# A change to a kernel

A Trainium2 kernel in raw Bass. Each change is traced through the code before it is run; then its result is given, and at the end why.

## The inputs

From the reference program:

~~~python
D_MODEL = 1024
BATCH = 1
SEQ = 512
DEPTH = 2
CHUNK = 64
Q_BLOCK = 128
PLE_DIM = 256
MIX_WIDTH = D_MODEL // 2
POOL_WINDOWS = (2, 4, 8, 16)
POOL_GROUPS = len(POOL_WINDOWS)
POOL_GROUP_DIM = MIX_WIDTH // POOL_GROUPS
CONV_WIDTH = 3
ATTN_HEADS = 4
ATTN_HEAD_DIM = MIX_WIDTH // (2 * ATTN_HEADS)
ATTN_V_DIM = 2 * ATTN_HEAD_DIM
ATTN_QK_WIDTH = ATTN_HEADS * 2 * ATTN_HEAD_DIM
ATTN_V_WIDTH = ATTN_HEADS * ATTN_V_DIM
N_BRANCHES = 3
D_IN = 4 * MIX_WIDTH + 2 * ATTN_QK_WIDTH + ATTN_V_WIDTH + N_BRANCHES * D_MODEL
D_FF = 4 * D_MODEL
EPS = 1e-6
NEG_INF = -1e30
GRID_W = 64
CTX_LEN = 256
N_EVEN = (DEPTH + 1) // 2
N_ODD = DEPTH // 2
N_MOD = 6
D_FF_2 = 4 * D_MODEL
HEAD_DIM = D_MODEL // 16
MLA_HEADS = 8
MLA_NOPE = HEAD_DIM
MLA_ROPE = HEAD_DIM // 2
MLA_V = HEAD_DIM
MLA_Q_LORA = 3 * D_MODEL // 8
MLA_KV_LORA = D_MODEL // 4
GQA_HEADS = 8
GQA_KV_HEADS = 2
GQA_DIM = HEAD_DIM
ATTN_IN = sum(ATTN_PARTS)
MIX_WIDTH_2 = MLA_HEADS * MLA_V + GQA_HEADS * GQA_DIM
def setup_inputs(seed=0):
    out = dict(first_inputs(seed))
    for name, value in second_inputs(seed + 1).items():
        if name != "x":
            out[name + "_2"] = value
    return out
def setup_inputs(seed=0):
    import zlib
    import numpy as np
    out = dict(_drawn_inputs(seed))
    spreads = {}
    factors = {'lam_q1': 4.707,
     'lam_q2': 3.337,
     'norm_ple_g': 3.513,
     'ctx_2': 7.004,
     'norm2_g_2': 8.0,
     'a_q_a_g_2': 8.0,
     'a_w_q_b_2': 5.865,
     'a_kv_a_g_2': 8.0,
     'a_q_norm_g_2': 33.458,
     'a_k_norm_g_2': 32.538,
     'h_f_freq_2': 25.332,
     'final_g_2': 2.736,
     'h_w_in_2': 3.159,
     'h_conv_w_2': 3.365,
     'h_conv_b_2': 8.0,
     'h_f_w1_2': 3.28,
     'h_f_w2_2': 3.31,
     'h_f_b2_2': 3.405,
     'h_f_w3_2': 3.234,
     'h_f_b3_2': 7.055,
     'h_f_w4_2': 3.024,
     'h_skip_2': 8.0,
     'h_w_out_2': 3.19}
    for name, (base, spread) in spreads.items():
        noise = np.random.default_rng([zlib.crc32(name.encode()), seed]).standard_normal(out[name].shape)
        drawn = base * np.exp(spread * noise) if base else spread * noise
        out[name] = jnp.asarray(drawn.astype(out[name].dtype))
    for name, factor in factors.items():
        out[name] = (out[name] * factor).astype(out[name].dtype)
    return out
~~~

## The kernel

This version passes the check below. Parts that the changes do not touch are left out, as marked.

~~~python
import math
from contextlib import ExitStack
import numpy as np
import concourse.bass as bass
from concourse import mybir
F32 = mybir.dt.float32
FR = mybir.dt.float32r
ALU = mybir.AluOpType
ACT = mybir.ActivationFunctionType
AXX = mybir.AxisListType.X
S = 512
D = 1024
NC = 256
# ... lines 14 to 19 stand in the diff
    out = []
    for l in range(2):
        out += [("norm_mix_g", l, "t", 8), ("pool_scale", l, "t", 4), ("conv_w", l, "j", 12),
                ("q_norm_g", l, "dup", 1), ("k_norm_g", l, "dup", 1),
                ("lam_q1", l, "pad", 1), ("lam_q2", l, "pad", 1), ("lam_k1", l, "pad", 1), ("lam_k2", l, "pad", 1),
                ("sub_norm_g", l, "t", 1), ("norm_mlp_g", l, "t", 8), ("norm_ple_g", l, "t", 8),
                ("b_mod_2", l, "t", 48), ("norm1_g_2", l, "t", 8), ("norm2_g_2", l, "t", 8)]
    out += [("a_q_a_g_2", 0, "t", 3), ("a_kv_a_g_2", 0, "t", 2),
            ("a_q_norm_g_2", 0, "dup", 1), ("a_k_norm_g_2", 0, "dup", 1),
            ("h_conv_w_2", 0, "j", 72), ("h_conv_b_2", 0, "t", 24),
            ("h_f_b1_2", 0, "pad", 1), ("h_f_b2_2", 0, "pad", 1), ("h_f_b3_2", 0, "dup", 1),
            ("h_f_freq_2", 0, "jdup", 3), ("h_skip_2", 0, "j", 16), ("final_g_2", None, "t", 8)]
    return out
def param_columns():
    at, n = {}, 0
    for name, l, _, k in param_layout():
        at[(name, l)] = n
        n += k
    return at, n
def constants():
    c = {}
    c["ident"] = np.eye(128)
    c["ones"] = np.ones((128, 128))
    bd = np.zeros((128, 128))
    bd[:64, :64] = 1
    bd[64:, 64:] = 1
    c["bd"] = bd
    def rot(n, groups, nf):
# ... lines 48 to 62 left out
def tables():
    t = np.arange(S)
# ... lines 65 to 72 left out
    M = [np.concatenate([np.full((64, S), x), table(f, 8)], 0) for f, x in ((np.cos, 1.0), (np.sin, 0.0))]
    M = [np.concatenate([m, np.zeros((32, S))], 0) for m in M]
    k = np.arange(S) + 0.5
    ang = 2.0 * np.pi * np.outer(t, k) / 1024.0
    w = TWO_PI * t.astype(np.float32) / S
    tn = (t.astype(np.float32) / np.float32(S)).astype(np.float32)
    bands = np.linspace(1e-4, 7, 8, dtype=np.float32)
    fw = (np.float32(TWO_PI) * t.astype(np.float32) / np.float32(S)).astype(np.float32)[:, None] * bands[None]
# ... lines 81 to 84 left out
    deltas = np.abs(np.linspace(lo, hi, D, dtype=np.float32))
    window = np.exp((-tn[:, None] * deltas[None]).astype(np.float32).astype(np.float64))
    out = {"ropeG": np.concatenate(G, 1), "ropeM": np.concatenate(M, 1),
           "C": np.cos(ang), "S": np.sin(ang), "CT": np.cos(ang).T / 512.0, "ST": np.sin(ang).T / 512.0,
           "window": window}
    order = np.concatenate([t[0::2], t[1::2]])
    for n in ("C", "S"):
        out[n] = out[n][order, :256]
    for n in ("CT", "ST"):
        out[n] = out[n][:256, order]
    out["window"] = window[order]
    feats = feats[order]
    out = {k: np.ascontiguousarray(v.astype(np.float32)) for k, v in out.items()}
    f = feats.astype(np.float32)
    fh = (f.view(np.uint32) & np.uint32(0xFFFFF000)).view(np.float32)
    parts = [x.reshape(4, 128, 17).transpose(1, 0, 2).reshape(128, 68) for x in (f, fh, f - fh)]
    out["feats"] = np.concatenate(parts, 1)
    return out
def loads():
    out = []
    def load(tag, done, *pieces, split=True):
        p = max(x[2] for x in pieces)
        n = sum(x[-1] for x in pieces)
        out.append((tag, pieces, p, n, split, done))
    def piece(name, l, r0, kt, c0, nc, p=128):
        return (name, l, p, r0, kt, c0, nc, kt * nc)
    def mlp(M, l, up, down):
# ... lines 112 to 121 stand in the diff
        for j in range(2):
            load(("v", l, j), ("sum", ("v", l, j, 3)), piece("w_in", l, 0, 8, 3072 + 256 * j, 256))
        for name, c0 in (("pa", 0), ("cx", 512), ("cc", 1536)):
            for j in range(2):
                load((name, l, j), ("sum", (name, l, 2 * j + 1)), piece("w_in", l, 0, 8, c0 + 256 * j, 256))
        load(("pw", l), ("sum", ("pw", l, 3)), *[piece("pool_w", (l, g), 0, 1, 0, 128) for g in range(4)], split=False)
        for j in range(2):
            load(("cb", l, j), ("sum", ("cb", l, 2 * j + 1)), piece("w_in", l, 0, 8, 1024 + 256 * j, 256))
        for f in range(12):
            br, j = divmod(f, 4)
            load(("g", l, br, j), ("sum", ("g", l, br, 2 * j + 1)), piece("w_in", l, 0, 8, 3584 + 1024 * br + 256 * j, 256))
            if br < 2:
                load(("bo", l, br, j), ("sum", ("bo", l, br, 2 * j + 1)),
                     piece(("w_pool_out", "w_conv_out")[br], l, 0, 4, 256 * j, 256))
        for j in range(4):
            load(("ao", l, j), ("sum", ("ao", l, 2 * j + 1)), piece("w_attn_out", l, 0, 4, 256 * j, 256))
        for j in range(4):
            load(("wo", l, j), ("sum", ("wo", l, 2 * j + 1)), piece("w_o", l, 0, 8, 256 * j, 256))
        mlp(l, l, "w_up", "w_down")
        for j in range(4):
            load(("pg", l, j), ("sum", ("pg", l, 2 * j + 1)), piece("w_ple_gate", l, 0, 8, 256 * j, 256))
            if j % 2 == 0:
                load(("pj", l, j), ("pj_lo", (l, j)), piece("w_ple_proj", l, 0, 2, 256 * j, 512), split=False)
    A, B = "a_w_in_2", "a_w_kv_b_2"
    load(("kv",), ("sum", ("kv", 1, 1)), piece(A, 0, 0, 8, 384, 256))
    load(("gk",), ("sum", ("kr", 1)), *[piece(A, 0, k * 128, 1, a, n) for k in range(8)
                                        for a, n in ((1184, 128), (1184, 64), (640, 32), (1184, 32))])
    load(("cq",), ("sum", ("cq", 1)), piece(A, 0, 0, 8, 0, 256))
    for j in range(2):
        load(("gq", j), ("sum", ("gq", 2 * j + 1)), piece(A, 0, 0, 8, 672 + 256 * j, 256))
    load(("gv",), ("sum", ("gv", 5)), *[piece(A, 0, k * 128, 1, a, 128) for k in range(8) for a in (256, 1312)])
    load(("vm",), ("sum", ("vm", 5)), *[piece(B, 0, 128 * k, 1, 128 * h + 64, 64) for k in range(2) for h in range(8)])
    for h in range(8):
        load(("hd", h), ("sum", ("hq", h)), piece("a_w_q_b_2", 0, 0, 3, 96 * h, 96), piece(B, 0, 0, 2, 128 * h, 128))
    for j in range(4):
        load(("aw", j), ("sum", ("aw", 2 * j + 1)), piece("a_w_out_2", 0, 0, 8, 256 * j, 256))
    mlp(2, 0, "mlp_w1_2", "mlp_w2_2")
    for j in range(12):
        load(("hw", j), ("sum", ("hw", j, 1)), piece("h_w_in_2", 0, 0, 8, 256 * ((j + 8) % 12), 256))
        if j == 3:
            load(("ct",), ("sum", ("iv", 3, 1, 3)), *[(n, None, 128, 128 * f, 1, 0, 512, 512) for f in range(2) for n in ("CT", "ST")],
                 split="own")
    for j in range(4):
        load(("ho", j), ("sum", ("ho", 2 * j + 1)), piece("h_w_out_2", 0, 0, 8, 256 * j, 256))
# ... lines 166 to 174 left out
class Book:
    def __init__(self):
        self.value, self.count, self.owner, self.bank, self.place = {}, {}, {}, {}, {}
        self.counted = False
class Lane:
# ... lines 180 to 185 left out
    def then_inc(self, sem, key, by=1):
        at = SHARED.get(sem, sem)
        if self.eng is None:
# ... lines 189 to 196 left out
    def wait_ge(self, sem, key):
        if self.eng is None:
            return
        n, at = self.book.value[sem, key], SHARED.get(sem, sem)
        if self.held.get(at, 0) < n:
            self.eng.wait_ge(self.sems[at], n)
            self.held[at] = n
    def settle(self):
        if self.sig is None:
# ... lines 206 to 216 left out
    def tensor_scalar(self, out, a, s1, s2, op0, op1=None):
        if op1 is None:
# ... lines 219 to 226 left out
    def reciprocal(self, out, in_):
        return self.put(self.eng and self.eng.reciprocal(out, in_))
    def reduce_max(self, out, in_):
        return self.put(self.eng and self.eng.reduce_max(out, in_, AXX))
    def dma_start(self, out, in_):
        return self.put(self.eng and self.eng.dma_start(out, in_))
class Turns:
    def __init__(self, places, *held):
        self.places, self.n = list(places), 0
        self.free = [held for _ in self.places]
    def take(self, lane, *freed):
        i = self.n % len(self.places)
        for e in self.free[i]:
            lane.wait_ge(*e)
        self.free[i] = freed
        self.n += 1
        return self.places[i]
def allocate(nc, ctx):
    _, NP = param_columns()
    def sb(name, shape, dt=F32):
        return ctx.enter_context(nc.sbuf_tensor(name, shape, dt))
    def twice(name, other, shape):
        first = nc.sbuf_tensor(name, shape, F32)
        plain = first.__enter__()
        first.__exit__(None, None, None)
        return plain, sb(other, [shape[0], math.prod(shape[1:])], FR)
    FA, FB = twice("FA", "FB", [128, 14336])
# ... lines 254 to 261 stand in the diff
        MC=sb("MC", [128, 32]), XS=sb("XS", [128, 32]), SH=sb("SH", [128, 8, 2], FR),
        PS=ctx.enter_context(nc.psum_tensor("PS", [128, 8 * 512], F32)))
VM, KG, GV, GQ, KM, QM, PT, TM = 0, 3072, 4608, 5376, 7424, 8960, 9984, 13056
TG = QM
LQ, LK, LV, LM, LG = 0, 2048, 4096, 6144, 10240
SB, JUNK, MB = 1024, 3072, 4096
X1, CS, VV, XX = 0, 4096, 8192, 12288
TAPS, HID, W4S, KS, QR, W4, TAP1, FEAT = 0, 2048, 3072, 8192, 12288, 13312, 14080, 8192
MUL, ADD, SUB, MAX = ALU.mult, ALU.add, ALU.subtract, ALU.max
BLOCKS1 = [(h, q) for h in range(4) for q in range(4)]
FILL_AT = {n: i for i, n in enumerate([n for n in range(16) if n % 4][:11])}
BLOCKS2 = [(h, q) for h in range(16) for q in range(4)]
STEPS = [(0, 0), (0, 1), (1, 0), (1, 1)]
CHUNKS2 = [(s, 2, q, j) for q in range(4) for s in ("up", "dn") for j in range(4)]
HIDDEN_AT = {1 + n: n for n in range(3)}
TAPS_AT = {6 + 5 * s + t4: (s, t4) for s in range(4) for t4 in range(4)}
SPECTRA_AT = {7 + 5 * s + t4: (s, t4) for s in range(4) for t4 in range(4)}
WEIGHTS_AT = {5 + 5 * s: s for s in range(4)}
def build(nc, aps, bufs, ctx, plan, offset):
    at, _ = param_columns()
    Hs, UH, UL, raw, wh, wl, RH, RL, FA, SC, PB, PR, CO, ST, MOD, MC, XS, SH, PS = (bufs[n] for n in (
        "Hs", "UH", "UL", "raw", "wh", "wl", "RH", "RL", "FA", "SC", "PB", "PR", "CO", "ST", "MOD", "MC", "XS", "SH", "PS"))
    FB, HB = bufs["FB"], bufs["HB"]
    wall = aps["wall"]
    book = Book()
    index = {x[0]: i for i, x in enumerate(plan)}
    halves_of = [i for i, x in enumerate(plan) if x[4]]
    ring = [i for i in halves_of if plan[i][4] is True]
    place = {i: s for s, i in enumerate(ring)}
    def before(i):
        return place[i] if i in place else place[next(x for x in ring if x > i)]
# ... lines 293 to 299 left out
        return PR[0:p, c:c + 1]
    def ps(key, n=512, p=128, o=0):
        b = book.bank[key] if book.counted else 0
        return PS[0:p, 512 * b + o:512 * b + o + n]
    def fa(o, n, p=128):
        return FA[0:p, o:o + n]
    def fat(o, k, n=512):
        return FA[:, o + k * n:o + (k + 1) * n]
    def sc(i, a=16, b=528, p=128):
        return SC[0:p, i, a:b]
    def scr(key, a=16, b=528, p=128):
        return sc(book.place[key] if book.counted else 0, a, b, p)
    def U(k):
        return (UH[:, k, :], UL[:, k, :])
    def R(k):
        return (RH[:, k, :], RL[:, k, :])
    UHf, ULf = UH[:, :, :].rearrange("p a b -> p (a b)"), UL[:, :, :].rearrange("p a b -> p (a b)")
    RHf, RLf = RH[:, :, :].rearrange("p a b -> p (a b)"), RL[:, :, :].rearrange("p a b -> p (a b)")
    def pairf(o, n):
        return (RHf[:, o:o + n], RLf[:, o:o + n])
    def C(k):
        return pairf(2048 + NC * k, NC)
    def whole(tag):
        i = index[tag]
        return raw[0:plan[i][2], (i % RAWS) * RAWN:(i % RAWS) * RAWN + plan[i][3]]
    def pair(tag, o, n=128):
        if tag == ("cs",):
            return FB[:, CS + o:CS + o + n], FB[:, CS + 2048 + o:CS + 2048 + o + n]
# ... lines 328 to 334 stand in the diff
    Z, T = [PB[:, 1024:1536], SSQ, sc(2), sc(3)], [PB[:, 0:512], PB[:, 512:1024]]
    NST = ST[:, 7, 0:4]
    LATE, TWICE, SHIFTED, IN_U = (1, 2, 4, 5), (0, 3, 7, 8, 9), (7, 8, 9), (0, 3, 6, 9)
    def X(n, k):
        return U(k) if n in IN_U else R(k)
    def hid(M, k):
        return R(k) if M == 3 else U(k)
    def taps(x):
        return FB[:, TAPS + 512 * x:TAPS + 512 * x + 512], FB[:, TAPS + 1024 + 512 * x:TAPS + 1536 + 512 * x]
    def spectrum(f, x):
        return fa(KS + 2048 * f + 512 * x, 512), fa(KS + 2048 * f + 1024 + 512 * x, 512)
    def conv_tile(k):
        return fat(X1, k % 8) if k < 16 else fat(VV, k - 16)
    def by_parity(k):
        return fat(VV, k).rearrange("p (a two) -> p two a", two=2)
    def window(s, t4):
        return PB[:, 512 + 512 * (t4 % 2):1024 + 512 * (t4 % 2)]
    def root(s):
        return MC[:, 16 + 4 * s:20 + 4 * s]
    def rstd(n):
        return fa(KM, 512) if n in (2, 5) else SSQ
    def gain(n, k):
        return col(*mix_norm(n), k) if n < 6 else MC[:, k:k + 1]
    def proj(o, n):
        return UHf[:, 2048 + o:2048 + o + n], ULf[:, 2048 + o:2048 + o + n]
    lam = [(XS[:, 16 + 6 * l + 4:16 + 6 * l + 5], XS[:, 16 + 6 * l + 5:16 + 6 * l + 6]) for l in range(2)]
    lam_init = [0.8 - 0.6 * math.exp(-0.3 * l) for l in range(2)]
    def u_made(n, k):
# ... lines 363 to 393 left out
    def tensor_program(p):
# ... lines 395 to 426 left out
        def first_x(tag, keys, frees, n):
# ... lines 428 to 435 left out
            for k in range(8):
# ... lines 437 to 449 left out
                elif k == 2:
                    square_sums(n)
                elif k == 5:
# ... lines 453 to 481 left out
        def filters(c):
# ... lines 483 to 496 left out
            if c in SPECTRA_AT:
                s, t4 = SPECTRA_AT[c]
                par = t4 // 2
                p.wait_ge("w_lo", ("cs",))
                for f in range(2):
                    for x in range(2):
# ... lines 503 to 506 left out
                        three(ps(key), pair(("cs",), 1024 * x + 256 * t4 + 128 * f), taps(x), t4 % 2 == 0, t4 % 2 == 1)
# ... lines 508 to 526 left out
                    p.matmul(ps(key), FB[0:64, HID + 512 + 128 * t4:HID + 640 + 128 * t4], w[0:64], False, True).then_inc("sum", key)
# ... lines 528 to 544 left out
        def layer(l):
# ... lines 546 to 573 left out
            p.wait_ge("raw%d" % (index["pw", l] % RAWS), ("pw", l))
# ... lines 575 to 616 left out
            def fill(f, head=None):
# ... lines 618 to 620 left out
                for m in range(2):
# ... lines 622 to 624 left out
                    if head == 3 and m == 0:
                        for k, (w, x, _) in enumerate(items):
# ... lines 627 to 629 left out
                            elif k == 7:
# ... lines 631 to 633 left out
                    if m == 0 and head is not None:
# ... lines 635 to 694 left out
        def both(tag, key, o, stride=256):
            p.wait_ge("w_lo", tag)
            take(key + (0,), ("a_in", key + (0,)))
            group(key + (0,), ps(key + (0,), NC), [(pair(tag, stride * k + o), C(k), [("c_lo", k)]) for k in range(8)])
# ... lines 699 to 712 left out
        def second_attention():
# ... lines 714 to 763 left out
            for t in range(6):
# ... lines 765 to 767 left out
                for k in range(8):
                    if t < 2:
                        h, lo = C(k)
# ... lines 771 to 787 left out
            def head(h, part):
# ... lines 789 to 795 left out
                elif part == 1:
# ... lines 797 to 881 left out
        def hyena():
            low, high = range(4), range(4, 8)
            def chunk(j):
                tag = ("hw", j)
# ... lines 886 to 888 left out
                else:
                    from_x(tag, keys, [[("hw", (j, m))] for m in range(2)], 8, of=low)
# ... lines 891 to 900 left out
            def spectra(s, f):
                p.wait_ge("w_lo", ("cs",))
                for x in range(2):
                    for par in range(2):
                        key = ("sv", s, f, 2 * x + par)
                        take(key, ("z1", (s, f)), of=high)
                        group(key, ps(key), [(pair(("cs",), 1024 * x + 256 * k + 128 * f), U(k), [("sg_lo", (s, k))])
# ... lines 908 to 956 left out
            chunk(9)
            spectra(3, 0)
            inverse(2, 1)
            chunk(10)
            chunk(11)
            spectra(3, 1)
            inverse(3, 0)
            for j in range(2):
                out_part(j, range(4))
            inverse(3, 1, of=high)
            for j in range(2):
                out_part(j, range(4, 8))
            for j in range(2, 4):
                p.wait_ge("w_lo", ("ho", j))
                for m in range(2):
                    key = ("ho", 2 * j + m)
                    take(key, ("h_ho", 2 * j + m))
                    group(key, ps(key), [(pair(("ho", j), 256 * k + 128 * m), R(k), [("ym_lo", k)]) for k in range(8)])
        lambdas()
        for l in range(2):
            layer(l)
        second_attention()
        mlp(2, 7)
        hyena()
        mlp(3, 9)
        square_sums(10)
        spread(10)
# ... lines 984 to 991 stand in the diff
                if t == ("cs",):
                    a.wait_ge("sum", ("bv", 63))
# ... lines 994 to 1001 stand in the diff
            if n == 0:
                a.wait_ge("ld_par", 0)
            else:
                a.wait_ge("sum", X_LAST[n] if n != 3 or k < 4 else ("pr", 0, 7))
            if n == 7:
                a.wait_ge("sum", ("hq", 7))
            if n >= 7:
                a.wait_ge("gain", n)
            a.activation(X(n, k)[0], Hs[:, k, :], ACT.Copy, scale=gain(n, k)).then_inc("e_hi", (n, k))
        def stream(n, k):
            a.wait_ge(*h_made(n, k))
            if n in LATE or (n in TWICE and (n != 3 or k < 4)):
                early_hi(n, k)
            if k == 0 and n:
                if n in (2, 5):
                    a.wait_ge("r_x", (n // 3, 3, 7))
                elif n in (3, 6):
                    a.wait_ge("sum", ("ms", n - 1))
                else:
                    a.wait_ge("u_w", (n - 1, 7))
                if n in (1, 4):
                    a.wait_ge("sum", ("tr", n // 3, 15))
                if n == 7:
                    a.wait_ge("sum", ("bt", 63, 1))
                a.activation(SSQ, Hs[:, 0, :], ACT.Square).then_inc("h_sq", (n, 0))
                return
            if n:
# ... lines 1029 to 1031 left out
            s = book.place["sq", n, k] = two.take(a, freed)
# ... lines 1033 to 1036 left out
        def norm_hi(n, second=None, shift=None):
            for k in range(8):
                if k == 6 and second:
                    w_hi(second)
# ... lines 1041 to 1043 left out
                elif k < 7:
                    a.wait_ge("early", (n, k))
                else:
                    a.wait_ge("sum", {0: ("qk", 0, 1), 3: ("qk", 1, 1), 7: ("up", 2, 0, 1), 8: ("hw", 0, 1), 9: ("up", 3, 0, 1)}[n])
                if shift is None:
# ... lines 1049 to 1056 left out
        def filters(c):
# ... lines 1058 to 1085 left out
            if c in TAPS_AT:
                s, t4 = TAPS_AT[c]
                before = (s, t4 - 1) if t4 else (s - 1, 3)
                a.wait_ge("f_tap", (s, t4, 1))
                if before[0] < 0:
                    a.wait_ge("r_lo", (2, 0, 1))
                else:
                    a.wait_ge("f_ssq", before)
                    a.wait_ge("sum", ("fs",) + before)
# ... lines 1095 to 1102 left out
        def mlp(M, n):
            for q in range(4):
                for j in range(4):
                    w_hi(("up", M, q, j))
                    for k in (2 * j, 2 * j + 1):
# ... lines 1108 to 1112 left out
                        else:
# ... lines 1114 to 1118 left out
                            else:
                                a.wait_ge("sum", ("up", M, q, k))
                                s = book.place["relu", M, q, k] = two.take(a, ("r_lo", (M, q, k)))
# ... lines 1122 to 1134 left out
                for j in range(4):
                    w_hi(("dn", M, q, j))
# ... lines 1137 to 1141 left out
        def layer(l):
            n = 3 * l
            w_hi(("qk", l, 0))
# ... lines 1145 to 1150 left out
            for k in range(8):
                if k % 2 == 0:
                    w_hi(("qk", l, k // 2))
                a.wait_ge("qk_x", (l, k))
                s = book.place["hn", l, k] = hn.take(a, ("qk_n", (l, k)))
# ... lines 1156 to 1158 left out
            w_hi(("v", l, 0))
            head_root(6)
            for j in range(2):
                w_hi(("v", l, j))
# ... lines 1163 to 1168 left out
            for j in range(2):
                w_hi(("pa", l, j))
# ... lines 1171 to 1175 left out
            for j in range(2):
                w_hi(("cx", l, j))
# ... lines 1178 to 1180 left out
            for j in range(2):
                w_hi(("cc", l, j))
# ... lines 1183 to 1204 left out
            def turn(i):
                nk = 128 * (BLOCKS1[i][1] + 1)
                a.wait_ge("sum", ("tr", l, i))
                s = book.place["turn", l, i] = att.take(a, ("sum", ("av", l, i)))
                a.activation(sc(s, 16, 16 + nk), ps(("tr", l, i), nk), ACT.Copy).then_inc("p_t", (l, i))
            def out_square(h):
                a.wait_ge("o_x", (l, h))
                s = book.place["osq", l, h] = att.take(a, ("o_n", (l, h)))
# ... lines 1213 to 1216 left out
            def fill(f, head=None):
                br, j = divmod(f, 4)
                w_hi(("g", l, br, j))
                for k in (2 * j, 2 * j + 1):
                    if head != 3 or k % 2:
                        a.wait_ge("sum", ("g", l, br, k))
                    if br < 2:
                        s = gates.take(a, ("bo_v", (l, 0, k)) if br == 0 else ("mg", (l, k)))
                        book.place["gate", l, br, k] = s
# ... lines 1226 to 1233 left out
                    if k % 2 == 0 and head is not None and head < 3:
                        out_root(head)
                if br < 2:
                    w_hi(("bo", l, br, j))
            exps(0)
            for j in range(2):
                w_hi(("cb", l, j))
# ... lines 1241 to 1257 left out
            for j in range(4):
                w_hi(("ao", l, j))
# ... lines 1260 to 1263 left out
            for j in range(4):
                w_hi(("wo", l, j))
                for k in (2 * j, 2 * j + 1):
                    stream(n + 1, k)
            w_hi(("up", l, 0, 0))
            norm_root(n + 1)
            mlp(l, n + 1)
            w_hi(("pg", l, 0))
# ... lines 1272 to 1279 left out
            for j in range(4):
                w_hi(("pg", l, j))
                if j % 2 == 0:
                    a.wait_ge("raw%d" % (index["pj", l, j] % RAWS), ("pj", l, j))
# ... lines 1284 to 1297 left out
        def context_hi():
            for k in range(8):
                a.wait_ge("c_w", k)
                a.wait_ge("sum", ("pg", 1, 7))
                a.activation(C(k)[0], fa(PT + NC * k, NC), ACT.Identity, bias=MOD[:, 0, k, 1:2]).then_inc("c_hi", k)
# ... lines 1303 to 1305 left out
        def second_attention():
# ... lines 1307 to 1337 left out
            w_hi(("gk",))
            evict(("gk", 1), fa(KG + 256, 512), ps(("gk", 1)))
            evict(("kr", 1), fa(KM + 256, 512, 96), ps(("kr", 1), 512, 96))
            w_hi(("cq",))
# ... lines 1342 to 1344 left out
            def head_square(key):
# ... lines 1346 to 1350 left out
                before = {("k", 0): None, ("k", 1): ("kv_lo", (0, 1)), ("q", 0): ("kv_lo", (1, 1)), ("q", 1): ("j_x", ("k", 0)),
                          ("q", 2): ("j_x", ("k", 1)), ("q", 3): ("j_x", ("q", 0))}[key]
                job_square(key, [x], [job_tile(key)[0][:, 0:w]], [made] + ([before] if before else []))
# ... lines 1354 to 1359 left out
            for k in range(4):
                if k % 2 == 0:
                    w_hi(("gq", k // 2))
# ... lines 1363 to 1369 left out
            w_hi(("gv",))
# ... lines 1371 to 1376 left out
            w_hi(("vm",))
# ... lines 1378 to 1385 left out
            def head(h, part):
                x = h % 2
                if part == 0:
                    w_hi(("hd", h))
# ... lines 1390 to 1395 left out
                elif part == 1:
# ... lines 1397 to 1430 left out
            for j in range(4):
                w_hi(("aw", j))
                for k in (2 * j, 2 * j + 1):
                    stream(7, k)
        def om_hi(i):
            h, q = BLOCKS2[i]
            if h % 2 and q == 3:
                a.wait_ge("sum", ("bv", i))
                a.activation(UH[:, h // 2, :], ps(("bo2", h // 2)), ACT.Copy).then_inc("om_hi", h // 2)
        def hyena():
            conv = Turns([0, 1], ("pads", 0))
            def chunk(j):
                w_hi(("hw", j))
                if j == 0:
                    a.wait_ge("sum", ("fn", 3))
                    for f in range(2):
                        a.wait_ge("k_out%d" % f, 3)
                for m in range(2):
                    key, k = ("hw", j, m), 2 * ((j + 8) % 12) + m
                    s = conv.take(a, ("hw_y", k))
                    book.place[key] = s
                    if 8 <= k < 16:
                        a.wait_ge("vx_g", ((k - 8) // 4, k % 4))
                    middle = dict(bias=col("h_conv_b_2", 0, k), scale=col("h_conv_w_2", 0, 24 + k))
                    if j:
                        a.wait_ge("sum", key)
                        a.activation(sc(s, 8, 520), ps(key), ACT.Copy)
                        a.activation(conv_tile(k), ps(key), ACT.Identity, **middle).then_inc("hw", (j, m))
                    else:
                        a.wait_ge("hw_x", (0, m))
                        a.wait_ge("ws", 8)
# ... lines 1462 to 1469 stand in the diff
                    a.wait_ge("sum", ("sg", s, t4))
                    a.wait_ge("sum", ("sv", s - 1, 1, 3) if s else ("dn", 2, 3, 7))
                    a.activation(UH[:, t4, :], ps(("sg", s, t4)), ACT.Copy).then_inc("sg_hi", (s, t4))
                for i in range(4):
                    k = 4 * hf + i
                    a.activation(fat(VV, k), fat(VV, k), ACT.Copy, scale=col("h_skip_2", 0, 8 * od + k)).then_inc("xs", (s, i))
            def butterfly(s, f):
                for x in range(2):
                    a.wait_ge("sum", ("sv", s, f, 2 * x))
                    if (s, f) != (0, 0):
                        a.wait_ge("y_lo_g" if x == 0 else "p_odd", (s - 1 + f, 1 - f, 1))
                    a.activation(T[x], ps(("sv", s, f, 2 * x)), ACT.Copy).then_inc("bf_c", (s, f, x))
            def products(s, f):
                a.wait_ge("sum", ("iv", s - 1 + f, 1 - f, 3) if (s, f) != (0, 0) else ("dn", 2, 3, 7))
                for i, (e, x) in enumerate((("p_even", Z[1]), ("p_even", Z[3]), ("p_odd", Z[0]), ("p_odd", T[0]))):
                    a.wait_ge(e, (s, f, i % 2))
                    a.activation(UH[:, 4 + i, :], x, ACT.Copy).then_inc("y_hi", (s, f, i))
            def mixed(hf):
                for k in range(4 * hf, 4 * hf + 4):
                    a.wait_ge("vx", (2 + hf, k % 4))
                    a.wait_ge("sum", ("hw", 11, 1))
                    a.activation(RH[:, k, :], fat(VV, k), ACT.Copy).then_inc("ym_hi", k)
            chunk(0)
            chunk(1)
            chunk(2)
            signal(0)
            chunk(3)
# ... lines 1497 to 1520 left out
            w_hi(("ho", 0))
# ... lines 1522 to 1526 left out
            for j in range(4):
                w_hi(("ho", j))
# ... lines 1529 to 1533 left out
        for k in range(4):
            a.dma_start(Hs[:, 2 * k:2 * k + 2, :], xv[:, 2 * k:2 * k + 2, :]).then_inc("ld_x%d" % k, 0, 16)
        for k in range(8):
            stream(0, k)
            if k == 1:
                w_hi(("qk", 0, 0), 0)
        for l in range(2):
            a.wait_ge("sum", ("lam", l))
            x = XS[:, 16 + 6 * l:22 + 6 * l]
            a.activation(x[:, 2:4], ps(("lam", l), 2), ACT.Exp).then_inc("lam_e", l)
        for l in range(2):
            layer(l)
        w_hi(("kv",))
        context_hi()
        second_attention()
        w_hi(("up", 2, 0, 0))
        norm_root(7)
        norm_hi(7, ("up", 2, 0, 1), lambda k: MOD[:, 0, 24 + k, 0:1])
        mlp(2, 7)
        w_hi(("hw", 0))
        norm_root(8)
        norm_hi(8, ("hw", 1), lambda k: MOD[:, 1, k, 0:1])
        hyena()
        w_hi(("up", 3, 0, 0))
        norm_root(9)
        norm_hi(9, ("up", 3, 0, 1), lambda k: MOD[:, 1, 24 + k, 0:1])
        mlp(3, 9)
        norm_root(10)
# ... lines 1562 to 1569 stand in the diff
                v.wait_ge("w_hi", t)
                v.tensor_tensor(lo, whole(t), h.bitcast(F32), SUB).then_inc("w_lo", t)
                done[0] += 1
        def rstd_h(n):
            v.wait_ge("sum", ("ms", n))
            v.tensor_scalar(NST, ps(("ms", n), 4), 1.0 / D, EPS, MUL, ADD).then_inc("ms", n)
            v.wait_ge("rt", n)
            v.reciprocal(NST, NST)
            v.settle()
            s = book.place["diag", n] = pairs.take(v, ("sum", ("rsb", n)))
            v.tensor_tensor(sc(s).rearrange("p (a b) -> p a b", a=4),
                            ident.rearrange("p (a b) -> p a b", a=1).to_broadcast([128, 4, 128]),
                            NST.rearrange("p (a b) -> p a b", b=1).to_broadcast([128, 4, 128]), MUL).then_inc("diag", n)
            v.wait_ge("sum", ("rsb", n))
            v.tensor_copy(rstd(n), ps(("ms", n))).then_inc("rs", n)
        def early_low(n, k):
            v.wait_ge("e_hi", (n, k))
            h, lo = X(n, k)
            v.stt(lo, Hs[:, k, :], gain(n, k), h.bitcast(F32), MUL, SUB).then_inc("e_lo", (n, k))
        def gains(n):
            name, l, sec = mod_norm(n)
            c = at[(name, l)]
            v.wait_ge("modb", l)
            v.stt(MC[:, 0:8], MOD[:, l, 8 * sec + 8:8 * sec + 16, 0], 1.0, PR[:, c:c + 8], ADD, MUL)
            if n in SHIFTED:
                s = MOD[:, l, 8 * sec:8 * sec + 8, 0]
                v.tensor_copy(SH[:, :, 0], s)
                v.settle()
# ... lines 1598 to 1604 left out
        def norm_low(n, k, shift=None):
            h, lo = X(n, k)
            v.wait_ge("u_hi", (n, k))
            if shift is None:
# ... lines 1609 to 1611 left out
        def norm(n):
# ... lines 1613 to 1618 left out
            for k in range(8):
                v.wait_ge(*h_made(n, k))
                s = book.place["u", n, k] = pairs.take(v, *u_made(n, k))
# ... lines 1622 to 1626 left out
        def add_h(event, key, src, k, gate=None):
            if gate is None:
# ... lines 1629 to 1712 left out
        def mlp(M, n):
            gate = gate_of(M)
            for q in range(4):
                for j in range(4):
                    w_lo(("up", M, q, j))
                    for k in (2 * j, 2 * j + 1):
                        if M < 2 or (q == 0 and j == 0):
                            s = book.place["relu", M, q, k] = pairs.take(v, ("r_lo", (M, q, k)))
# ... lines 1721 to 1762 left out
        def layer(l):
# ... lines 1764 to 1837 left out
            for k in range(4):
                s = book.place["ya", l, k] = 2 + k % 2
# ... lines 1840 to 1875 left out
            def fill(f, head=None):
                br, j = divmod(f, 4)
                w_lo(("g", l, br, j))
                if head is not None:
# ... lines 1880 to 1889 left out
                if head is not None:
# ... lines 1891 to 1895 left out
            for j in range(2):
                w_lo(("cb", l, j))
                for k in (2 * j, 2 * j + 1):
                    s = book.place["yb", l, k] = 2 + k % 2
# ... lines 1900 to 1953 left out
            for j in range(4):
# ... lines 1955 to 1959 left out
                for k in (2 * j, 2 * j + 1):
                    s = book.place["pg", l, k] = pairs.take(v, ("h_pl", (l, k)))
# ... lines 1962 to 1992 left out
        def context_low():
            for k in range(8):
                h, lo = C(k)
                v.wait_ge("c_hi", k)
                v.stt(lo, fa(PT + NC * k, NC), MOD[:, 0, k, 1:2], h.bitcast(F32), ADD, SUB).then_inc("c_lo", k)
        def second_attention():
# ... lines 1999 to 2003 left out
            def latent(m):
# ... lines 2005 to 2010 left out
                for i in range(2):
                    s = book.place["kvw", m, i] = pairs.take(v, ("kv_lo", (m, i)))
# ... lines 2013 to 2089 left out
            for k in range(3):
                s = book.place["cqw", k] = pairs.take(v, ("cq_lo", k))
# ... lines 2092 to 2131 left out
                    v.wait_ge("om_hi", pr)
                    v.tensor_tensor(UL[:, pr, :], ps(("bo2", pr)), UH[:, pr, :].bitcast(F32), SUB).then_inc("om_lo", pr)
                if i + 2 < 64:
                    h, q = BLOCKS2[i + 2]
                    if 1 <= h < 7 and q < 3:
                        head(h + 1, q)
            for j in range(4):
                w_lo(("aw", j))
                for k in (2 * j, 2 * j + 1):
                    v.wait_ge("sum", ("aw", k))
                    v.wait_ge("h_pl", (1, k))
                    add_h("h_aw", k, ps(("aw", k)), k, MOD[:, 0, 16 + k, 0:1])
                    if k:
                        early_low(7, k - 1)
            early_low(7, 7)
        def hyena():
            v.wait_ge("u_lo", (8, 7))
            v.memset(SC[:, 0:2, 520:528], 0.0).then_inc("pads", 0)
            def chunk(j):
                w_lo(("hw", j))
                for m in range(2):
                    k = 2 * ((j + 8) % 12) + m
                    x, y = book.place["hw", j, m] if book.counted else 0, conv_tile(k)
                    if j == 0:
                        v.wait_ge("sum", ("hw", 0, m))
                        v.tensor_tensor(sc(x, 8, 520), ps(("hw", 0, m)), SSQ, MUL).then_inc("hw_x", (0, m))
                    v.wait_ge("hw", (j, m))
# ... lines 2159 to 2166 stand in the diff
                    v.tensor_tensor(UL[:, t4, :], ps(("sg", s, t4)), UH[:, t4, :].bitcast(F32), SUB).then_inc("sg_lo", (s, t4))
            def products(s, f):
                even0, odd0, even1, odd1 = (ps(("sv", s, f, i)) for i in range(4))
                k0, k1, k2, k3 = (fat(XX, i) for i in range(4))
                before = (s - 1 + f, 1 - f)
                for x in range(2):
                    even, odd = ps(("sv", s, f, 2 * x)), ps(("sv", s, f, 2 * x + 1))
                    v.wait_ge("bf_c", (s, f, x))
                    v.wait_ge("sum", ("sv", s, f, 2 * x + 1))
                    v.tensor_tensor(even, *((T[x], odd) if x == 0 else (odd, T[x])), SUB)
                    v.tensor_tensor(odd, T[x], odd, ADD)
                if before[0] >= 0:
                    gated(*before)
                v.wait_ge("k_in", (s, f))
                if before[0] >= 0:
                    v.wait_ge("y_lo_g", before + (0,))
                v.settle()
                v.tensor_tensor(Z[0], odd0, k0, MUL)
                v.tensor_tensor(Z[1], odd1, k1, MUL).then_inc("z_m", (s, f, 0))
                v.tensor_tensor(Z[2], even0, k2, MUL)
                v.tensor_tensor(Z[3], even1, k3, MUL).then_inc("z_m", (s, f, 1))
                v.tensor_tensor(T[0], odd0, k1, MUL)
                v.tensor_tensor(odd1, odd1, k0, MUL)
                v.tensor_tensor(T[1], even0, k3, MUL)
                v.tensor_tensor(even1, even1, k2, MUL).then_inc("m_t", (s, f))
                v.settle()
                v.tensor_tensor(T[0], T[0], odd1, ADD)
# ... lines 2194 to 2285 left out
        w_lo(("hw", 0))
# ... lines 2287 to 2410 left out
    def sync_program(s):
        where = {}
        for M in range(2):
# ... lines 2414 to 2416 left out
        def weights(r):
            tag, _, p, n, _, _ = plan[r]
            if r >= RAWS:
                before = plan[r - RAWS]
                if before[4]:
                    s.wait_ge("w_lo", before[0])
                else:
                    s.wait_ge(*before[5])
            s.dma_start(whole(tag), wall[offset[r]:offset[r] + p * n].rearrange("(p n) -> p n", p=p)).then_inc(
                "raw%d" % (r % RAWS), tag, 16)
# ... lines 2427 to 2438 left out
        def filter_loads(c):
# ... lines 2440 to 2449 left out
            if c - 1 in TAPS_AT:
# ... lines 2451 to 2453 left out
                elif i:
# ... lines 2455 to 2471 left out
        for r, x in enumerate(plan):
# ... lines 2473 to 2484 left out
            if tag in CHUNKS2:
                filter_loads(CHUNKS2.index(tag))
            if tag == ("hw", 2):
                s.wait_ge("h_dn", (2, 3, 7))
                s.dma_start(aps["spill"], Hs[:, :, :].rearrange("p a b -> p (a b)")).then_inc("spill", 0, 16)
            for t, i, f in ((("hw", 4), 0, 0), (("hw", 7), 0, 1), (("hw", 8), 1, 0), (("hw", 9), 1, 1), (("hw", 10), 2, 0), (("hw", 11), 2, 1),
# ... lines 2491 to 2493 left out
            if tag == ("ho", 3):
                s.wait_ge("sum", ("iv", 3, 1, 3))
                for i, (k, n) in enumerate(((0, 2), (2, 6))):
                    s.dma_start(Hs[:, k:k + n, :].rearrange("p a b -> p (a b)"), aps["spill"][:, S * k:S * (k + n)]).then_inc(
# ... lines 2498 to 2525 left out
def kernel(**inputs):
    import numpy as _np
    import concourse.bacc as _bacc
# ... lines 2529 to 2535 left out
    for name, l, form, n in param_layout():
        a = x[name] if l is None else x[name][l]
        if form in ("t", "j"):
            cols.append(tiles(a))
        elif form == "dup":
            cols.append(_np.concatenate([a, a])[:, None])
        elif form == "jdup":
# ... lines 2543 to 2548 left out
    cs = constants()
    arrays["consts"] = _np.ascontiguousarray(_np.concatenate([cs[n] for n in CONSTS], 1))
# ... lines 2551 to 2553 left out
    arrays["ropeG"] = x["ropeG"]
    arrays["ropeM"] = x["ropeM"]
    arrays["feats"] = _np.ascontiguousarray(x["feats"])
    arrays["w1"] = _np.ascontiguousarray(_np.broadcast_to(x["h_f_w1_2"][0].reshape(1, 17 * 64), (128, 17 * 64)))
    win = x["window"].reshape(4, 128, 2, 512).transpose(2, 0, 1, 3)
    arrays["window"] = _np.ascontiguousarray(win)
    w4 = x["h_f_w4_2"][0].reshape(64, 2, 2, 2, 512).transpose(2, 3, 0, 1, 4).reshape(4, 64, 1024)
    arrays["w4"] = _np.ascontiguousarray(_np.concatenate([w4, w4], 1))
    w2, w3 = x["h_f_w2_2"][0], x["h_f_w3_2"][0]
    arrays["w23"] = _np.ascontiguousarray(_np.concatenate([w2, w3, w3], 1))
    both = _np.concatenate([x["c_2"][0], x["c_ctx_2"].reshape(-1)])
    arrays["crow"] = _np.ascontiguousarray(_np.broadcast_to(both[None], (128, 2 * D)))
    wm = x["w_mod_2"].transpose(0, 2, 1).reshape(2, 24, 2, 128, D)
    arrays["wmod"] = _np.ascontiguousarray(wm.transpose(0, 1, 3, 2, 4)).reshape(48, 128, 2 * D)
    plan = loads()
    offset, n = [], 0
    for _, _, p, w, _, _ in plan:
        offset.append(n)
        n += p * w
    wall = _np.empty((n,), _np.float32)
    for off, (_, pieces, p, w, _, _) in zip(offset, plan):
        dst = wall[off:off + p * w].reshape(p, w)
        c = 0
        for name, l, pp, r0, kt, c0, ncol, width in pieces:
            a = x[name]
            for i in () if l is None else l if isinstance(l, tuple) else (l,):
                a = a[i]
            blk = a[r0:r0 + pp * kt, c0:c0 + ncol].reshape(kt, pp, ncol).transpose(1, 0, 2)
# ... lines 2582 to 2588 stand in the diff
    aps["spill"] = nc.dram_tensor("spill", [128, 8 * S], _mybir.dt.float32).ap()
    aps["kspec"] = nc.dram_tensor("kspec", [8, 128, 2048], _mybir.dt.float32).ap()
    ctx = ExitStack()
    bufs = allocate(nc, ctx)
    with ctx:
        build(nc, aps, bufs, ctx, plan, offset)
    r = _run(nc, [{"in_" + k: v for k, v in arrays.items()}], core_ids=[0])
    return _np.ascontiguousarray(r.results[0]["outT"].T)[None]
~~~

## The check

Each version is built for the chip and then run in the instruction-level simulator with its race detector on. The run must end, and the outputs must be finite and agree with the reference within bounds. A version can fail by a data race, a semaphore race, a deadlock, NaN or inf, wrong values, a read of memory that it has not written, or a refusal by the build. The simulator fills memory that was never written with NaN and refuses most reads of bytes that still belong to an earlier tile.

## Change 1, to the kernel above

~~~diff
--- before.py
+++ after.py
@@ -14,6 +14,7 @@
 EPS = 1e-6
 RAWN = 2048
 RAWS = 2
+PLACES = 3
 NEG = -1e30
 TWO_PI = 2.0 * math.pi
 def param_layout():
@@ -112,10 +113,10 @@
         for q in range(4):
             for j in range(4):
                 load(("up", M, q, j), ("sum", ("up", M, q, 2 * j + 1)), piece(up, l, 0, 8, 1024 * q + 256 * j, 256))
-                if M == 2 and q == 0 and j == 1:
-                    load(("cs",), ("sum", ("sv", 3, 1, 3)), *[piece(n, None, 0, 4, 0, 256) for n in ("C", "S")], split="own")
             for j in range(4):
                 load(("dn", M, q, j), ("sum", ("dn", M, q, 2 * j + 1)), piece(down, l, 1024 * q, 8, 256 * j, 256))
+                if M == 2 and q == 0 and j == 0:
+                    load(("cs",), ("sum", ("sv", 3, 1, 3)), *[piece(n, None, 0, 4, 0, 256) for n in ("C", "S")], split="own")
     for l in range(2):
         for i, c0 in enumerate((2048, 2304, 2560, 2816)):
             load(("qk", l, i), ("sum", ("qk", l, 2 * i + 1)), piece("w_in", l, 0, 8, c0, 256))
@@ -254,8 +255,8 @@
     Hs, HB = twice("Hs", "HB", [128, 8, S])
     return dict(
         FA=FA, FB=FB, Hs=Hs, HB=HB, UH=sb("UH", [128, 8, S], FR), UL=sb("UL", [128, 8, S], FR),
-        raw=sb("raw", [128, RAWS * RAWN]), wh=sb("wh", [128, RAWS * RAWN], FR),
-        wl=sb("wl", [128, RAWS * RAWN], FR),
+        raw=sb("raw", [128, RAWS * RAWN]), wh=sb("wh", [128, PLACES * RAWN], FR),
+        wl=sb("wl", [128, PLACES * RAWN], FR),
         RH=sb("RH", [128, 8, S], FR), RL=sb("RL", [128, 8, S], FR),
         SC=sb("SC", [128, 4, 528]), PB=sb("PB", [128, 2304]), PR=sb("PR", [128, NP]),
         CO=sb("CO", [128, sum(CWIDTH)]), ST=sb("ST", [128, 8, 8]), MOD=sb("MOD", [128, 2, 48, 2]),
@@ -328,7 +329,7 @@
         if tag == ("ct",):
             return HB[:, o:o + n], HB[:, 2048 + o:2048 + o + n]
         i = index[tag]
-        a = (place[i] % RAWS) * RAWN + o
+        a = (place[i] % PLACES) * RAWN + o
         return (wh[0:plan[i][2], a:a + n], wl[0:plan[i][2], a:a + n])
     SSQ = PB[:, 1792:2304]
     FQ = PB[:, 0:512]
@@ -984,8 +985,10 @@
     def scalar_program(a):
         done = [0]
         two = Turns([0, 1])
-        def w_hi(tag, ahead=1):
-            while done[0] < len(halves_of) and before(halves_of[done[0]]) <= place[index[tag]] + ahead:
+        def blocked(tag):
+            return any(plan[x][4] is False for x in range(index[tag] + 1, halves_of[done[0]] - 1))
+        def w_hi(tag, ahead=2):
+            while done[0] < len(halves_of) and before(halves_of[done[0]]) <= place[index[tag]] + ahead and not blocked(tag):
                 i = halves_of[done[0]]
                 t = plan[i][0]
                 a.wait_ge("raw%d" % (i % RAWS), t)
@@ -994,8 +997,8 @@
                 elif t == ("ct",):
                     a.wait_ge("spill", 0)
                     a.wait_ge("u_w", (8, 7))
-                elif place[i] >= RAWS:
-                    a.wait_ge(*plan[ring[place[i] - RAWS]][5])
+                elif place[i] >= PLACES:
+                    a.wait_ge(*plan[ring[place[i] - PLACES]][5])
                 a.activation(pair(t, 0, plan[i][3])[0], whole(t), ACT.Copy).then_inc("w_hi", t)
                 done[0] += 1
         def early_hi(n, k):
@@ -1462,8 +1465,6 @@
                         a.activation(sc(s, 8, 520), sc(s, 8, 520), ACT.Identity, bias=ST[:, 5, m:m + 1])
                         a.settle()
                         a.activation(conv_tile(k), sc(s, 8, 520), ACT.Identity, **middle).then_inc("hw", (0, m))
-                if j < 11:
-                    w_hi(("hw", j + 1))
             def signal(s):
                 od, hf = STEPS[s]
                 for t4 in range(4):
@@ -1562,8 +1563,10 @@
     def vector_program(v):
         done = [0]
         pairs = Turns([2, 3])
-        def w_lo(tag, ahead=1):
-            while done[0] < len(halves_of) and before(halves_of[done[0]]) <= place[index[tag]] + ahead:
+        def blocked(tag):
+            return any(plan[x][4] is False for x in range(index[tag] + 1, halves_of[done[0]] - 1))
+        def w_lo(tag, ahead=2):
+            while done[0] < len(halves_of) and before(halves_of[done[0]]) <= place[index[tag]] + ahead and not blocked(tag):
                 i = halves_of[done[0]]
                 t = plan[i][0]
                 h, lo = pair(t, 0, plan[i][3])
@@ -2159,8 +2162,6 @@
                     v.stt(y, sc(x, 7, 519), col("h_conv_w_2", 0, k), y, MUL, ADD)
                     v.settle()
                     v.stt(y, sc(x, 9, 521), col("h_conv_w_2", 0, 48 + k), y, MUL, ADD).then_inc("hw_y", k)
-                if j < 11:
-                    w_lo(("hw", j + 1))
             def signal(s):
                 for t4 in range(4):
                     v.wait_ge("sg_hi", (s, t4))
@@ -2582,7 +2583,7 @@
             dst[:pp, c:c + width] = blk.reshape(pp, width)
             c += width
     arrays["wall"] = wall
-    nc = _bacc.Bacc("TRN2", target_bir_lowering=False, num_devices=1)
+    nc = _bacc.Bacc("TRN2", target_bir_lowering=False, num_devices=1, dynamic_dma_scratch_size=1024)
     aps = {n: nc.dram_tensor("in_" + n, list(a.shape), _mybir.dt.float32, kind="ExternalInput").ap()
            for n, a in arrays.items()}
     aps["out"] = nc.dram_tensor("outT", [D, S], _mybir.dt.float32, kind="ExternalOutput").ap()
~~~

### Trace

1. The hunks, in order.
- `PLACES = 3` is a new constant.
- The `("cs",)` load moves from after `("up", 2, 0, 1)` to after `("dn", 2, 0, 0)`. This shifts plan indices and raw parity.
- `wh` and `wl` grow from 4096 to 6144 columns.
- `pair` takes its slot modulo `PLACES`.
- `w_hi` gets `ahead=2` and `blocked`.
- Its release wait becomes `place[i] - PLACES`.
- The scalar `chunk` loses `w_hi(("hw", j + 1))`.
- `w_lo` gets `ahead=2` and `blocked`.
- The vector `chunk` loses `w_lo(("hw", j + 1))`.
- `Bacc` gets `dynamic_dma_scratch_size=1024`.

2. Space, in bytes per partition:
- FA 57344, Hs 16384, UH and UL 32768, raw 16384: 122880.
- wh and wl 2·6144·4 = 49152: 172032.
- RH and RL 32768: 204800.
- SC 8448 and PB 9216: 222464.
- PR: 2·111 + 133 = 355 columns, 1420 bytes: 223884.
- ST 256, MOD 768, MC 128, XS 128, SH 64: 225228.

The Trainium skill's SBUF page gives 224 KiB active (229376) with a 16 KiB descriptor scratch. If the argument is bytes per partition, about 228,200 remain, so CO may use about 2,960 bytes, or about 740 columns. The old total of 208844 + CO had to fit about 212,800, so CO is at most about 4,000. `CWIDTH` is left out; `ident`, `ones`, `bd` take 1536 bytes, and six 128-column constants would take 3072. The total cannot be closed from the printed lines. The scratch cut frees 15 KiB against 16 KiB of growth, so only about 1 KiB of old slack is used. A small risk of refusal stays. The printed DMAs go out through `a.dma_start` and `s.dma_start`; the skill's DMA page says HWDGE has no SBUF descriptor ring.

3. Slot reuse. Ring item at place 3 goes to slot 0, last held by place 0. The scalar waits `*plan[ring[place[i] - PLACES]][5]`, the last sum of place 0, before writing. `pair` uses the same modulus for writer and reader. The low half is written by Vector after `v.wait_ge("w_hi", t)`, so the same release covers it. Places 0 to 2 need no release. No race here.

4. Does `ahead=2` wait for a later event? At call T the furthest item is T+2, whose release is item T-1. Before it was T+1 with two slots, again T-1. The same point.

5. Raw slots stay at two. Load r waits `w_lo` of plan[r-2]. At call T, item T+2 therefore needs `w_lo(T)`, which Vector does at its own call T-2, after the scalar's `w_hi(T)` at its call T-2. Before, T+1 needed `w_lo(T-1)`, also from Vector's call T-2. The pairing is unchanged for plain sequences.

6. First trips. `w_hi(("qk", 0, 0), 0)` converts only qk0. `layer(0)` then calls with ahead 2: qk1 needs raw1, already free, and qk2 needs `w_lo(qk0)`. Vector's first call converts qk0 before it can wait on qk2, so the pair makes progress. Vector's startup lines are left out, but the first products need `w_lo(qk0)` before the norm sums that `rstd_h(0)` reads.

7. Unsplit loads. Load i waits for the `done` of any unsplit x ≤ i-2, and `blocked` tests exactly range(index[tag]+1, i-1).
- pw: indices cc1=0, pw=1, cb0=2, cb1=3. At call cc1, cb0 has an empty range and passes. cb1 has {pw} and stops. At call cb0, cb1 waits for pw's sum, as before.
- pj: pg0=0, pj0=1, pg1=2, pg2=3, pj2=4, pg3=5. At call pg0, pg1 passes and pg2 is blocked. At call pg1, pg2 needs `pj_lo(l,0)`, also needed before. pg3 has range {3}, split, so it passes, and needs `w_lo(pg2)`, which Vector does at its own call pg1. That needs only `w_hi(pg2)`, issued just before by the scalar, so no cycle appears unless Vector's j=0 body needs later scalar work; that body is partly left out.
- Next qk0: at call pg2 the range contains pj2 and stops.

8. `("cs",)`: `before` gives the place of dn(2,0,1). At call up(2,0,3) it is within +2 and converts. Its scalar wait `("bv", 63)` is long met by then. The first use is `SPECTRA_AT` c=7, chunk dn(2,0,3), after `p.wait_ge("w_lo", ("cs",))`. The later position is early enough, and nothing printed reads it sooner.

9. Norm 8. `norm_hi(8, ("hw", 1), ...)` calls `w_hi` at k=6. It now reaches hw3, whose release is `("sum", ("hw", 0, 1))`. Does that sum need u(8,6), not yet written? Norm 8 is in `TWICE`, and chunk 0 is multiplied afterwards by `SSQ` (`hw_x`), so the first products use the early copy. The scalar also waits for that same sum at k=7. The old hw2 waited for it too. hw2's load lies near the spill, whose wait `h_dn(2,3,7)` comes from the finished mlp(2). This closes.

10. Removed calls in `chunk`. Old: the end of chunk j fetched hw j+2. New: the start of chunk j fetches it, releasing on hw j-1, whose sums chunk j-1 already read. For j=2: `("ct",)` and hw4 are taken at the start. `ct` waits `spill` and `u_w(8,7)`, both unchanged. hw4 needs `w_lo(hw3)`, done by Vector at the start of chunk 1. At chunk 11 the start now takes ho1, which the old code took only at `w_hi(("ho", 0))`.

11. That ho1 load stands behind the sync entries that load spectra. Entry hw11 carries (2,1); the entries for step 3 are left out. The tensor order puts `inverse(2, 1)` before `chunk(10)`, so products (2,0) and (2,1) are complete before the scalar can leave chunk 10. A step-3 entry waiting on products(3,0) ahead of ho1 would be tighter, and its tag is not printed.

12. `filter_loads(c)` sits in the same sync stream; at call T the scalar now needs load T+2 instead of T+1. The window tiles alternate by `t4 % 2`. A reuse wait on the tap two back means that load T+2 looks at tap T-1 at worst, whose chunk ends before call T. The waits themselves are left out, so one chunk of margin is spent without a printed proof.

13. `w_hi` and `w_lo` walk `halves_of` in the same order. `blocked` depends only on the plan and `done`, so increments stay in one order per semaphore. Both copies and subtractions keep their operand forms, legal on their engines. Values do not change.

14. Weighing. The printed lines show no race, no unwritten read and no changed arithmetic. The possible faults are a deadlock through unseen sync waits (steps 11, 12), then space (step 2). The riskiest new access is the third slot's overwrite, closed by `a.wait_ge(*plan[ring[place[i] - PLACES]][5])`, with `blocked` closing the unsplit loads. The forecast is a pass.

Verdict before the run: it passes the check (chance of passing: 68 in 100).

### Result

The version passed the check. It also gave the right result on a Trainium2 chip.

## Why change 1 passed

A near version deadlocked:

~~~text
DeadlockException: Deadlock detected!
simulate(): machine quiescent with 37 timeline(s) still parked — deadlock:
  core 0 I-17729: parked on SemWait { wait: SyncWait { sync_type: semaphore, id: 228, ant_name: Some("s_raw0"), wait_mode: sem_ge_imm, wait_value: Some(640), wait_reg: None }, receive_overhead_ns: 4 }
  core 0 I-21592: parked on SemWait { wait: SyncWait { sync_type: semaphore, id: 110, ant_name: Some("s_w_hi"), wait_mode: sem_ge_imm, wait_value: Some(77), wait_reg: None }, receive_overhead_ns: 7 }
[cut]
~~~

From that version to this one:

~~~diff
--- before.py
+++ after.py
@@ -986,6 +986,8 @@
         done = [0]
         two = Turns([0, 1])
+        def blocked(tag):
+            return any(plan[x][4] is False for x in range(index[tag] + 1, halves_of[done[0]] - 1))
         def w_hi(tag, ahead=2):
-            while done[0] < len(halves_of) and before(halves_of[done[0]]) <= place[index[tag]] + ahead:
+            while done[0] < len(halves_of) and before(halves_of[done[0]]) <= place[index[tag]] + ahead and not blocked(tag):
                 i = halves_of[done[0]]
                 t = plan[i][0]
@@ -1562,6 +1564,8 @@
         done = [0]
         pairs = Turns([2, 3])
+        def blocked(tag):
+            return any(plan[x][4] is False for x in range(index[tag] + 1, halves_of[done[0]] - 1))
         def w_lo(tag, ahead=2):
-            while done[0] < len(halves_of) and before(halves_of[done[0]]) <= place[index[tag]] + ahead:
+            while done[0] < len(halves_of) and before(halves_of[done[0]]) <= place[index[tag]] + ahead and not blocked(tag):
                 i = halves_of[done[0]]
                 t = plan[i][0]
~~~

The riskiest point is an unsplit load between two ring items. `weights(r)` waits `s.wait_ge(*before[5])` when `plan[r - RAWS]` is unsplit, and raw still has two slots while `w_hi` now reaches two places ahead. The rule is the code's: an engine must not wait for a load that is queued behind work which that engine does later.

The near version shows it. `s_raw0` at 640 is 640/16 = 40 loads of slot 0, so plan index 78. Counting the plan for layer 0 gives `("pg", 0, 0)` 75, `("pj", 0, 0)` 76, `("pg", 0, 1)` 77, `("pg", 0, 2)` 78. The halves up to 78 number 79 − 2 = 77, the `s_w_hi` value awaited. At the call for `("pg", 0, 0)` the scalar waits for load 78, which sync holds until `("pj_lo", (0, 0))`. The scalar's own wait for the `pj` load stands after that call. Sync's part is likely, since the message is cut.

`not blocked(tag)` closes this: for item 78 the range is {76}, which is unsplit. At the call for `("pg", 0, 1)` the range is empty, after that `pj` work. `w_lo` stops at the same place. Slot overwrite is closed by `ring[place[i] - PLACES]`, for which the release stays item T-1.

The trace in hindsight. The forecast was right, and by the right cause. Step 7 decided it: its local indices (pg0=0, pj0=1, pg2=3) are the near version's 75, 76 and 78, and "pg2 is blocked" is the point where that run stopped. Recounted, one clause is false: step 13 says that `blocked` depends only on the plan and `done`, but it also reads the `tag` of the call; the order that the step concludes still holds, since `done` only counts up. The sum 225228 in step 2, the release T-1 in step 4, and dn(2,0,1) for `cs` in step 8 all hold.

Steps 2, 11 and 12 rested on left-out lines: `CWIDTH`, the step-3 spectrum loads and the window waits; step 7 rested partly on an unseen Vector body. The pass settles that the build accepts the space, and that none of those waits closes a cycle in the simulator. The chip run gave the right result too.

To carry over. When a prefetch reaches one item further while the staging slots stay the same, list for each item the release that its load waits for, and check that this release does not depend, directly or through another engine, on work that the waiting engine does after the wait. Check the unsplit items in the plan first.
